# A change to a kernel

A Trainium2 kernel in Tile. Each change is traced through the code before it is run; then its result is given, and at the end why.

## The inputs

From the reference program:

~~~python
D_MODEL = 1024
BATCH = 1
SEQ = 512
DEPTH = 2
GRID_W = 64
CTX_LEN = 256
A_GROUPS = 4
A_GROUP_DIM = 128
A_WIDTH = A_GROUPS * A_GROUP_DIM
B_WIDTH = 512
CONV_WIDTH = 31
CONV_PAD = (CONV_WIDTH - 1) // 2
AB_IN = A_WIDTH + 2 * B_WIDTH
AB_MIX = A_WIDTH + B_WIDTH
C_HEADS = 4
C_KV_HEADS = 2
C_GROUP = C_HEADS // C_KV_HEADS
C_HEAD_DIM = 128
C_WIDTH = C_HEADS * C_HEAD_DIM
C_KV_WIDTH = C_KV_HEADS * C_HEAD_DIM
D_HEADS = 4
D_NOPE = 128
D_ROPE = 64
D_V = 128
Q_LORA = 384
KV_LORA = 256
D_WIDTH = D_HEADS * D_V
CD_IN = C_WIDTH + 2 * C_KV_WIDTH + Q_LORA + KV_LORA + D_ROPE
CD_SPLITS = [C_WIDTH, C_WIDTH + C_KV_WIDTH, C_WIDTH + 2 * C_KV_WIDTH,
             C_WIDTH + 2 * C_KV_WIDTH + Q_LORA, C_WIDTH + 2 * C_KV_WIDTH + Q_LORA + KV_LORA]
CD_MIX = C_WIDTH + D_WIDTH
Q_BLOCK = 128
ROPE_THETA = 10000.0
N_GROUPS = 4
EXPERTS_PER_GROUP = 8
N_EXPERTS = N_GROUPS * EXPERTS_PER_GROUP
TOP_K = 2
EXPERT_FF = 512
EXPERT_BLOCK = 128
N_MOD = 6
RMS_EPS = 1e-6
~~~

The reference program's inputs, by name, type and shape:

~~~text
x: float32 [1, 512, 1024]
c: float32 [1, 1024]
ctx: float32 [1, 256, 1024]
c_ctx: float32 [1024]
mod_w: float32 [2, 1024, 6144]
mod_b: float32 [2, 6144]
norm_mix_g: float32 [2, 1024]
norm_ffn_g: float32 [2, 1024]
w_in_ab: float32 [1, 1024, 1536]
conv_w: float32 [1, 31, 512]
conv_b: float32 [1, 512]
conv_norm_g: float32 [1, 512]
w_out_ab: float32 [1, 1024, 1024]
w_in_cd: float32 [1, 1024, 1728]
q_norm_g: float32 [1, 128]
k_norm_g: float32 [1, 128]
cq_norm_g: float32 [1, 384]
ckv_norm_g: float32 [1, 256]
w_uq: float32 [1, 384, 768]
w_ukv: float32 [1, 256, 1024]
w_out_cd: float32 [1, 1024, 1024]
router_grp_w: float32 [2, 1024, 4]
router_grp_b: float32 [2, 4]
router_exp_w: float32 [2, 1024, 32]
router_exp_b: float32 [2, 32]
exp_w_gate: float32 [2, 32, 1024, 512]
exp_w_up: float32 [2, 32, 1024, 512]
exp_w_down: float32 [2, 32, 512, 1024]
final_norm_g: float32 [1024]
~~~

## The kernel

This version passes the check below. Parts that the changes do not touch are left out, as marked.

~~~python
import math
from contextlib import ExitStack
import concourse.bass as bass
import concourse.tile as tile
from concourse import mybir
F32 = mybir.dt.float32
F32R = mybir.dt.float32r
BF = mybir.dt.bfloat16
I32 = mybir.dt.int32
AF = mybir.ActivationFunctionType
ALU = mybir.AluOpType
AX = mybir.AxisListType
PSUM = bass.MemoryType.PSUM
P = 128
D = 1024
KD = D // P
# ... lines 17 to 35 left out
K_ID, K_IOTA, K_TRI, K_PRM, K_I64 = 0, 128, 896, 1024, 1280
NCST = 1408
# ... lines 38 to 47 left out
class Kern:
# ... lines 49 to 65 left out
    def split(self, pool, src, shape, tag, eng="v", lo_tag=None, dep=None):
# ... lines 67 to 69 left out
        i = nc.scalar.activation(hi, src, AF.Copy)
        if dep is not None:
            self.after(i, dep.ins.name)
        if eng == "v":
            nc.vector.tensor_tensor(lo, src, hi, op=ALU.subtract)
        else:
            nc.gpsimd.tensor_tensor(lo, src, hi, op=ALU.subtract)
# ... lines 77 to 83 left out
    def mm3(self, outs, lhs, rhss, start, stop):
        T = Pinned(self.tc, self.nc.tensor) if self.fixed else self.nc.tensor
# ... lines 86 to 93 left out
    def setup(self):
        nc, tc, A = self.nc, self.tc, self.A
        E = self.ctx.enter_context
        self.const = E(tc.tile_pool(name="const", bufs=1))
        self.psum = E(tc.tile_pool(name="psum", bufs=7, space=PSUM))
        self.psg = E(tc.tile_pool(name="psg", bufs=1, space=PSUM))
# ... lines 100 to 103 left out
        for k in range(KD):
            t = c.tile([P, NT], F32, name=f"xt{k}")
# ... lines 106 to 115 left out
        nc.vector.memset(self.eps, EPS * (D // P))
# ... lines 117 to 121 left out
        self.cst = c.tile([P, NCST], F32, name="cst")
        self.ident = self.cst[:, K_ID:K_ID + P]
# ... lines 124 to 126 left out
        dp = self.ctx.enter_context(tc.tile_pool(name="dram", bufs=1, space=bass.MemoryType.DRAM))
        self.h2d = [dp.tile([NT, D], F32, name="h2d0"), dp.tile([NX, D], F32, name="h2d1")]
    def load_cst(self):
        self.tc.keep_in_program_order(self.nc.sync.dma_start(out=self.cst, in_=self.A["cst"]))
        self.nc.vector.tensor_copy(self.tri, self.cst[:, K_TRI:K_TRI + P])
# ... lines 132 to 134 left out
    def mod_seq(self, pools, lvs, kc):
# ... lines 136 to 138 left out
        for s in range(0, len(q) + kc, kc):
            new = []
            for i, (l, v, k) in enumerate(q[s:s + kc]):
                pool, tag = pools[i % len(pools)]
                w = pool.tile([P, D], F32, name=self.nm("mw"), tag=tag)
# ... lines 144 to 173 left out
    def mod_vec_g(self, pool, l, v):
        po = self.ps(True)
        for k in range(KD):
            w = pool.tile([P, D], F32, name=self.nm("mw"), tag="stg")
# ... lines 178 to 217 left out
    def rstd(self, *a):
        g = self.rstd_g(*a)
        while True:
            try:
                next(g)
            except StopIteration as e:
                return e.value
# ... lines 225 to 235 left out
    def norm_split(self, pool, tag, r, a, sh, segs, ks=range(KD), hp=None, htag=None):
# ... lines 237 to 239 left out
        for k in [*ks, None]:
            if k is not None:
# ... lines 242 to 244 left out
                for v, (o, w) in enumerate(segs):
                    s = slice(o, o + w)
# ... lines 247 to 249 left out
            for lo_, t_, s, bias, hi_ in todo:
                nc.vector.scalar_tensor_tensor(lo_[:, s], t_[:, s], bias, hi_[:, s], op0=ALU.add, op1=ALU.subtract)
            if k is not None:
                todo = [(lo, t, slice(o, o + w), sh[:, k, v:v + 1], hi) for v, (o, w) in enumerate(segs)]
# ... lines 254 to 277 left out
    def phase_a(self):
        nc, tc, A = self.nc, self.tc, self.A
        rt = ExitStack()
        rtp = rt.enter_context(tc.tile_pool(name="rtA", bufs=8, side="right"))
        stg = rt.enter_context(tc.tile_pool(name="stgA", bufs=4, side="right"))
        wsp = rt.enter_context(tc.tile_pool(name="wspA", bufs=6, side="right"))
        with ExitStack() as es:
            E = es.enter_context
            self.small = E(tc.tile_pool(name="smallA", bufs=2))
            mwp = E(tc.tile_pool(name="mwA", bufs=2))
            uf = E(tc.tile_pool(name="ufA", bufs=3))
            up = E(tc.tile_pool(name="upA", bufs=1))
            act = E(tc.tile_pool(name="actA", bufs=16))
            r = self.rstd(act, "a3", self.XT, SEG, D)
# ... lines 292 to 299 left out
            def head(q):
                po = self.ps(True)
                t = slice(2 * q, 2 * q + 2)
# ... lines 303 to 363 left out
            for c in range(4):
# ... lines 365 to 376 left out
                u = up.tile([P, LP], F32, name=f"u{c}", tag="u", bufs=4)
# ... lines 378 to 382 left out
            for gp in range(2):
                for mm in range(2):
# ... lines 385 to 387 left out
                    for p, (o, w) in zip(ps, SEG):
                        nc.scalar.activation(hi[:, o:o + w], p[:, :w], AF.Copy)
                        nc.vector.tensor_tensor(lo[:, o:o + w], p[:, :w], hi[:, o:o + w], op=ALU.subtract)
# ... lines 391 to 405 left out
            for g in range(4):
# ... lines 407 to 410 left out
                for tp in range(3):
                    po = self.ps()
                    for tt in range(2):
                        s = slice((2 * tp + tt) * P, (2 * tp + tt + 1) * P)
# ... lines 415 to 417 left out
                    nc.scalar.activation(o2, p2, AF.Copy)
                    nc.vector.tensor_tensor(ul[:, 2 * tp:2 * tp + 2, :], p2, o2, op=ALU.subtract)
                pp, pq, pc = self.ps(), self.ps(), self.ps()
                for t in range(4):
                    for q, po in enumerate((pp, pq)):
                        cs = slice(128 * q, 128 * q + 128)
                        ts = slice(258 * q, 258 * q + 258)
                        self.mm3([po[:, :258]], (uh[:, t, cs], ul[:, t, cs]), [(CX[t][0][:, ts], CX[t][1][:, ts])], t == 0, t == 3)
                for t in range(2):
                    for q in range(2):
                        cs = slice(128 * q, 128 * q + 128)
                        ts = slice(256 * q, 256 * q + 256)
                        self.mm3([pc[:, :256]], (uh[:, 4 + t, cs], ul[:, 4 + t, cs]), [(CC[t][0][:, ts], CC[t][1][:, ts])], t == 0 and q == 0, t == 1 and q == 1)
                qs = self.small.tile([P, 258], F32, name=self.nm("qs"), tag="qs")
                nc.scalar.activation(qs, pq[:, :258], AF.Copy)
                y = act.tile([P, NT], F32, name=self.nm("yf"), tag="a3")
                nc.vector.tensor_tensor(y[:, 0:257], pp[:, 0:257], qs[:, 0:257], op=ALU.subtract)
                nc.vector.tensor_tensor(y[:, 511:256:-1], pp[:, 1:256], qs[:, 1:256], op=ALU.add)
                nc.scalar.activation(y[:, NX:NT], pc[:, :256], AF.Copy)
# ... lines 437 to 445 left out
            for c in range(4):
                u, cw = us[c], convw[:, c, :]
                acc = act.tile([P, LO], F32, name=f"cv{c}", tag="a3c", bufs=4)
# ... lines 449 to 476 left out
    def rstd_fin(self, pool, tag, pss, segs, dim):
# ... lines 478 to 481 left out
        for p, (o, w) in zip(pss, segs):
            s = slice(o, o + w)
# ... lines 484 to 489 left out
    def phase_c(self, pss):
        nc, tc, A = self.nc, self.tc, self.A
        V, S, T = nc.vector, nc.scalar, nc.tensor
        rt = ExitStack()
        rtp = rt.enter_context(tc.tile_pool(name="rtC", bufs=8, side="right"))
        stg = rt.enter_context(tc.tile_pool(name="stgC", bufs=3, side="right"))
        wsp = rt.enter_context(tc.tile_pool(name="wspC", bufs=6, side="right"))
        with ExitStack() as es:
            E = es.enter_context
            pool = lambda n, b: E(tc.tile_pool(name=n, bufs=b, reuse_waits="tile"))
# ... lines 500 to 503 left out
            def wload(name, o, shape, dep=None):
                n = math.prod(shape)
                raw = stg.tile([P, n], F32, name=self.nm("wc"), tag="stg")
# ... lines 507 to 510 left out
            ahead = {i: wload("w_cd", i * D, (KD, P), self.squared) for i in order[:1]}
            a1 = self.mod_scale(1, 1, C_MIXG)
            r = self.rstd_fin(a3, "a3", pss, SEG, D)
            ended = self.ended
            for i in order[1:3]:
                ahead[i] = wload("w_cd", i * D, (KD, P), ended[0])
# ... lines 517 to 520 left out
            def proj(i, segs):
                wh, wl = ahead.pop(i) if i in ahead else wload("w_cd", i * D, (KD, P))
# ... lines 523 to 528 left out
            def grab(pool, tag, pss, segs):
                n = segs[-1][0] + segs[-1][1]
                t = pool.tile([P, n], F32, name=self.nm("gr"), tag=tag)
                for p, (o, w) in zip(pss, segs):
                    S.activation(t[:, o:o + w], p[:, :w], AF.Copy)
                return t
            def norm_g(pool, tag, xs, segs, dim, gcol, more=0):
                r = yield from self.rstd_g(pool, tag, xs, segs, dim, more)
                for i, x in enumerate(xs):
# ... lines 538 to 549 left out
            def values_g(kts, w_of, src, out):
                for tp in range(3):
                    po = self.ps(True)
                    for tt in range(2):
                        s = slice((2 * tp + tt) * P, (2 * tp + tt + 1) * P)
# ... lines 555 to 557 left out
                    vh = one.tile([P, 512], F32R, name=self.nm("vh"), tag="v", bufs=8)
                    vl = one.tile([P, 512], F32R, name=self.nm("vl"), tag="v", bufs=8)
                    S.activation(vh, po, AF.Copy)
                    V.tensor_tensor(vl, po, vh, op=ALU.subtract)
# ... lines 562 to 567 left out
            def score_unit(u):
                q = slice(P * u["qt"], P * u["qt"] + P)
# ... lines 570 to 574 left out
                st = self.small.tile([P, 8], F32, name=self.nm("st"), tag="st", bufs=4)
# ... lines 576 to 579 left out
                for i, (p, (o, w)) in enumerate(zip(pss, SEG)):
                    S.activation(pr[:, o:o + w], p[:, :w], AF.Exp, bias=st[:, 2:3], scale=u["scale"], accum_out=st[:, 3 + i:4 + i])
# ... lines 582 to 587 left out
            def trans_unit(u):
                q2 = u["qt"] % 2
                hv = u["half"]
# ... lines 591 to 594 left out
                for b in range(2):
# ... lines 596 to 601 left out
                    S.activation(dst, pv, AF.Copy)
                    V.tensor_tensor(hv["ptl"][b][:, :, P * q2:P * q2 + P], pv, dst, op=ALU.subtract)
            def value_unit(u):
                hv, out, qh = u["half"], u["out"], u["qt"] // 2
# ... lines 606 to 614 left out
                cs = slice(256 * qh, 256 * qh + 256)
                S.activation(oh[:, cs], po[:, :256], AF.Copy)
                V.tensor_tensor(ol[:, cs], po[:, :256], oh[:, cs], op=ALU.subtract)
            def units(qs, ks, vs, vc, scale, out, pool):
                us, half = [], None
                for qt in range(4):
                    if qt % 2 == 0:
                        half = {}
                    us.append(dict(qs=qs, ks=ks, vs=vs, vc=vc, scale=scale, out=out, pool=pool, qt=qt, half=half))
# ... lines 624 to 635 left out
            hd = lambda h: slice(P * h, P * h + P)
# ... lines 637 to 667 left out
            wv = [wload("w_v", q * D, (4, 256)) for q in range(2)]
# ... lines 669 to 701 left out
            def mla_kn(h):
# ... lines 703 to 711 left out
                for p, (o, w) in zip(pss, SEG):
                    S.activation(nh[:, o:o + w], p[:, :w], AF.Copy)
                    V.tensor_tensor(nl[:, o:o + w], p[:, :w], nh[:, o:o + w], op=ALU.subtract)
# ... lines 715 to 727 left out
            for i in range(35):
# ... lines 729 to 733 left out
                elif i < 32:
                    h = (i - 16) // 4
                    if i % 4 == 0:
                        m = MH[h]
                        rows = slice(64 * (h % 2), 64 * (h % 2) + 64)
                        us = units([m["QN"], m["QR"]], [m["KN"], (C["KR"][0][rows], C["KR"][1][rows])], m["VD"], hd(h % 2), 192 ** -0.5, OM[h], (rtp, "rt"))
# ... lines 740 to 747 left out
    def moe(self, l, segs, outp, rt, last=False):
        nc, tc, A = self.nc, self.tc, self.A
        V, S, T, G = nc.vector, nc.scalar, nc.tensor, nc.gpsimd
# ... lines 751 to 756 left out
        with ExitStack() as es:
            E = es.enter_context
            ring = E(tc.tile_pool(name=f"ring{l}", bufs=7, reuse_waits="tile"))
            wp = E(tc.tile_pool(name=f"moep{l}", bufs=1, reuse_waits="tile"))
# ... lines 761 to 763 left out
            def keep(shape, dt=F32, tag=None, bufs=1, q=0):
                nm = self.nm("mk")
                if tag is None:
                    return wp.tile([P] + list(shape), dt, name=nm, tag=nm)
                if shared[0] is not None:
                    if (tag, q) not in shared[0]:
                        shared[0][tag, q] = wk.tile([P] + list(shape), dt, name=nm, tag=tag, bufs=bufs)
                    return shared[0][tag, q]
                return wk.tile([P] + list(shape), dt, name=nm, tag=tag, bufs=bufs)
# ... lines 773 to 786 left out
            zb = keep([256], BF)
# ... lines 788 to 806 left out
            def logit_shift():
# ... lines 808 to 816 left out
                diag(G, da[0], a2[:, :, 0])
                if nv == 1:
                    dsh[0] = sm(KD, P)
                    diag(G, dsh[0], sh2[:, :, 0])
# ... lines 821 to 823 left out
            def load_parts():
                for e in range(NE):
                    for h in range(3):
                        a = slot() if len(lq) % 8 != 6 else spare[0].tile([P, 4096], F32, name=self.nm("ring"), tag="ring")
                        src = A["gu"][l, e, h] if h < 2 else A["dn"][l, e]
                        for c in ((slice(0, 2048), slice(2048, 4096)) if 3 * e + h >= 3 * NE - 2 else (slice(0, 4096),)):
# ... lines 830 to 842 left out
            def stats(k):
                for t_ in range(nt):
                    T.matmul(G3[:, t_, 0:36], self.XT[k][:, P * t_:P * t_ + P], rwa[vt(t_)][:, k, :], start=False, stop=False)
                if k == 0:
                    S.activation(ssum, self.XT[k][:, :n], AF.Square)
                else:
                    S.activation(sqb, self.XT[k][:, :n], AF.Square)
# ... lines 850 to 859 left out
            spare.append(E(tc.tile_pool(name=f"ringx{l}", bufs=1, reuse_waits="tile")))
            wk = E(tc.tile_pool(name=f"moew{l}", bufs=1, reuse_waits="tile"))
            xg = wk.tile([P, D], F32, name="xg")
            xs = wk.tile([P, D], F32, name="xs")
            k3 = lambda t: t.rearrange("p (k c) -> p k c", k=KD)
            V, S, T, G = (Pinned(tc, e) for e in (nc.vector, nc.scalar, nc.tensor, nc.gpsimd))
            if nv == 2:
                da[1], dsh[0], dsh[1] = (k3(t) for t in (xg, xs, keep([D], tag="y3", bufs=3)))
                for t, c in ((dsh[0], sh2[:, :, 0]), (dsh[1], sh2[:, :, 1]), (da[1], a2[:, :, 1])):
                    diag(G, t, c)
            else:
                G.memset(xs, 0.0)
                G.memset(xg, 0.0)
# ... lines 873 to 876 left out
            shr = [keep([D], tag="xt", bufs=2) for _ in range(nv)]
            def shift_rows(v, hh):
                po = self.ps()
                T.matmul(po, self.ones, dsh[v][:, 4 * hh:4 * hh + 4, :].rearrange("p k c -> p (k c)"), start=True, stop=True)
                return lambda: S.activation(shr[v][:, 512 * hh:512 * hh + 512], po, AF.Copy)
            tms = {}
            def token_major(t_):
                tm = keep([D], tag="y3", bufs=3)
# ... lines 885 to 892 left out
            def evac(t_, hh, X):
                tm, pos_, done = tms[t_]
                cs_ = slice(512 * hh, 512 * hh + 512)
                if X is G:
                    S.activation(tm[:, cs_], pos_[hh], AF.Copy, scale=r[:, t_:t_ + 1])
                    G.tensor_tensor(tm[:, cs_], tm[:, cs_], shr[vt(t_)][:, cs_], op=ALU.add)
                else:
                    V.scalar_tensor_tensor(tm[:, cs_], pos_[hh], r[:, t_:t_ + 1], shr[vt(t_)][:, cs_], op0=ALU.mult, op1=ALU.add)
# ... lines 901 to 911 left out
            V.tensor_scalar(u, G3[:, :, 36], 1.0 / D, EPS, op0=ALU.mult, op1=ALU.add)
            S.activation(w, u, AF.Ln)
            S.activation(r, w, AF.Exp, scale=-0.5)
# ... lines 915 to 919 left out
            for hh in range(2):
                evac(0, hh, G)
# ... lines 922 to 927 left out
            for hh in range(2):
                evac(1, hh, G)
            if nv == 2:
# ... lines 931 to 933 left out
                evac(2, 1, G)
            else:
                for t_ in (2, 3):
                    token_major(t_)
                evac(2, 1, G)
# ... lines 939 to 942 left out
            def first_max(vals, w, c0, q):
                m = sm(nt)
                V.tensor_reduce(m, vals, axis=AX.X, op=ALU.max)
                V.tensor_tensor(q, vals, bc(m, w), op=ALU.is_equal)
# ... lines 947 to 949 left out
                V.tensor_tensor(q, q, bc(qm, w), op=ALU.is_equal)
# ... lines 951 to 964 left out
            O = keep([2, nt, 32], tag="xto")
# ... lines 966 to 969 left out
            ob = keep([nt, 32], BF)
            V.tensor_tensor(ob, O[:, 0], O[:, 1], op=ALU.add)
            RH = keep([2, nt, 160], BF)
            for q in range(2):
                G.tensor_tensor(RH[:, q, :, 0:32], O[:, q], bc(self.cols[:, C_TOK:C_TOK + nt], 32), op=ALU.mult)
                G.tensor_tensor(RH[:, q, :, 32:64], O[:, q], bc(self.cols[:, C_TKL:C_TKL + nt], 32), op=ALU.mult)
# ... lines 976 to 984 left out
            for t_ in range(3, nt):
                if nv == 2:
                    token_major(t_)
                    evac(t_, 1, G)
# ... lines 989 to 1001 left out
            x2 = sm(2, nt * 32)
            Of = O.rearrange("p k t e -> p k (t e)")
            rk = sm(2 * nt)
            V.tensor_tensor(x2, pr[:, :32 * nt][:, None, :].to_broadcast([P, 2, 32 * nt]), Of, op=ALU.mult)
            V.tensor_reduce(rk, x2.rearrange("p k (t e) -> p (k t) e", e=32), axis=AX.X, op=ALU.add)
            ck = sm(2 * nt)
            O3 = O.rearrange("p k t e -> p (k t) e")
            x3 = x2.rearrange("p k (t e) -> p (k t) e", e=32)
            evac(3, 0, V)
            if nv == 1:
                evac(3, 1, V)
            V.tensor_tensor(x3, O3, capf[:, None, :].to_broadcast([P, 2 * nt, 32]), op=ALU.mult)
            V.tensor_reduce(ck, x3, axis=AX.X, op=ALU.add)
            rs = keep([2 * nt])
            V.tensor_tensor(rs, rk, ck, op=ALU.subtract)
            pos = sm(2 * nt)
            big = sm(2 * nt)
            if nv == 2:
                evac(4, 0, V)
            V.tensor_tensor(pos, rk, sgn, op=ALU.mult)
            V.tensor_tensor(pos, pos, base, op=ALU.add)
            V.tensor_scalar(big, rs, 0.0, 4096.0, op0=ALU.is_ge, op1=ALU.mult)
            V.tensor_tensor(pos, pos, big, op=ALU.add)
            if nv == 2:
                evac(5, 0, V)
            oh = []
            for q in range(2):
                x = keep([nt, P], BF, tag="Sx", bufs=2)
                V.tensor_tensor(x, self.cst[:, K_IOTA:K_IOTA + P][:, None, :].to_broadcast([P, nt, P]), bc(pos[:, nt * q:nt * q + nt], P), op=ALU.is_equal)
                oh.append(x)
            def placed(c):
                po = self.ps()
                for q in range(2):
                    for t_ in range(nt):
                        T.matmul(po[:, :c.stop - c.start], oh[q][:, t_, :], RH[:, q, t_, c], start=t_ == 0 and q == 0, stop=t_ == nt - 1 and q == 1)
                return po
            pb = placed(slice(0, 64))
            idf, idi = keep([16]), keep([16], I32)
            V.tensor_reduce(idf, pb[:, 0:64].rearrange("p (h a b) -> p a h b", h=2, b=2), axis=AX.XY, op=ALU.add)
            V.tensor_scalar(idf, idf, -1.0, None, op0=ALU.add)
            V.tensor_copy(idi, idf)
            def gather(pr_):
                return G.indirect_dma_start(
                    out=xg, out_offset=None, in_=h2d,
                    in_offset=bass.IndirectOffsetOnAxis(ap=idi[:, pr_:pr_ + 1], axis=0),
                    bounds_check=n - 1, oob_is_err=False)
            gather(0)
            if nv == 1:
                eng[0] = G
                load(2)
                eng[0] = nc.sync
            ge = sm(nt, 4)
            V.tensor_tensor(ge, Gl, bc(gm, 4), op=ALU.subtract)
            S.activation(ge, ge, AF.Exp)
            ex = sm(nt)
            V.tensor_tensor(ex, m2, m1, op=ALU.subtract)
            S.activation(ex, ex, AF.Exp)
            gs = sm(nt)
            V.tensor_reduce(gs, ge, axis=AX.X, op=ALU.add)
            ww, wl = sm(2, nt), sm(2, nt)
            V.scalar_tensor_tensor(ww[:, 0], ex, 1.0, gs, op0=ALU.add, op1=ALU.mult)
            V.reciprocal(ww[:, 0], ww[:, 0])
            V.tensor_tensor(ww[:, 1], ww[:, 0], ex, op=ALU.mult)
            wb = keep([3, 2, nt], BF)
            for j, (a, b) in enumerate(((ww, wl), (wl, ww), (ww, None))):
                V.tensor_copy(wb[:, j], a)
                if b is not None:
                    V.tensor_tensor(b, a, wb[:, j], op=ALU.subtract)
            for j in range(3):
                for q in range(2):
                    V.tensor_tensor(RH[:, q, :, 64 + 32 * j:96 + 32 * j], O[:, q], bc(wb[:, j, q], 32), op=ALU.mult)
            third = lambda ap: ap.rearrange("p (j e) -> p e j", j=3)
            pb = placed(slice(64, 160))
            tb = keep([32])
            V.tensor_reduce(tb, third(pb[:, 0:96]), axis=AX.X, op=ALU.add)
            wd = keep([2, 32])
            def slot_weights():
                for q in range(2):
                    pw = self.ps()
                    T.matmul(pw[:, :32], self.cst[:, K_PRM + P * q:K_PRM + P * q + P], tb, start=True, stop=True)
# ... lines 1082 to 1088 stand in the diff
            V.tensor_tensor(bm, ov[:, :, None].to_broadcast([P, 32, 12]), ccol(C_BLK, 12, 32), op=ALU.is_gt)
            V.tensor_reduce(nbf[:, 0], bm, axis=AX.X, op=ALU.add)
            V.tensor_tensor(nbf[:, 1], cnt, capf, op=ALU.min)
# ... lines 1092 to 1098 stand in the diff
            self.whole = False
            rsk = rs.rearrange("p (k t) -> p k t", k=2)
            def spill_ids(cur, c):
                pq = self.ps()
                for q in range(2):
                    d = rsk[:, q]
                    if cur is not None:
                        d = keep([nt], tag="rd")
                        V.tensor_scalar(d, rsk[:, q], cur, None, op0=ALU.subtract)
                    x = keep([nt, P], BF, tag="Sx", bufs=2)
                    V.tensor_tensor(x, self.cst[:, K_I64:K_I64 + P][:, None, :].to_broadcast([P, nt, P]), bc(d, P), op=ALU.is_equal)
                    for t_ in range(nt):
                        r_ = RH[:, q, t_, :][:, c]
                        T.matmul(pq[:, :r_.shape[-1]], x[:, t_, :], r_, start=q == 0 and t_ == 0, stop=q == 1 and t_ == nt - 1)
                return pq
            def spill_cols(f, i, pq, w):
                V.tensor_reduce(f[:, 0], pq[:, 0:2 * w].rearrange("p (h e) -> p e h", h=2), axis=AX.X, op=ALU.add)
                V.tensor_scalar(f[:, 0], f[:, 0], -1.0, None, op0=ALU.add)
                V.tensor_copy(i, f[:, 0])
                V.tensor_reduce(f[:, 1], third(pq[:, 2 * w:5 * w]), axis=AX.X, op=ALU.add)
            sf, si = keep([2, 32]), keep([32], I32)
            def spill_table():
                spill_cols(sf, si, spill_ids(None, slice(0, 160)), 32)
            def spill_first():
                for e in range(2):
                    with tc.If(value(0, e, 12) > 0):
                        spill_gather(e, si[:, e:e + 1])
            def weights(e):
                a = lq[3 * e:3 * e + 3]
                return ([g.rearrange("p (k c f) -> p k c f", k=4, c=2) for g in a[:2]], a[2].rearrange("p (k d) -> p k d", k=4))
            after = []
            def xpose(src, rows, tag, bufs):
                np_ = rows.stop - rows.start
                xt = keep([KD, np_], tag=tag, bufs=bufs)
                for hh in range(2):
                    po = self.ps()
                    for q in range(4):
                        k = 4 * hh + q
                        T.transpose(po[:, np_ * q:np_ * q + np_], src[rows, P * k:P * k + P], self.ident[rows, rows])
                    dst = xt[:, 4 * hh:4 * hh + 4, :]
                    sv = po[:, :4 * np_].rearrange("p (q c) -> p q c", q=4)
                    if hh:
                        V.tensor_copy(dst, sv)
                    else:
                        S.activation(dst, sv, AF.Copy)
                return xt
            def gate_up(W, xt, s, wcol, mid=None, own=False):
                po = self.bank() if own else self.ps()
                for k in range(KD):
                    if mid and k == KD // 2:
                        mid()
                    for c in range(2):
                        i = T.matmul(po[64 * c:64 * c + 64, :], xt[:, k, s], W[0][k // 4][:, k % 4, c, :], start=k == 0, stop=k == KD - 1)
                        if own and k == 0 and after:
                            self.after(i, after[-1])
                sg = keep([256], tag="sg")
                S.activation(sg, po[:, :256], AF.Silu)
                h = keep([256], tag="h")
                V.scalar_tensor_tensor(h, sg, wcol, po[:, 256:], op0=ALU.mult, op1=ALU.mult)
                return h
            def down(W, h, mid=None):
                po = self.ps()
                for b in range(2):
                    T.transpose(po[:, P * b:P * b + P], h[:, P * b:P * b + P], self.ident)
                ht = keep([2, P], tag="ht")
                S.activation(ht, po[:, :256].rearrange("p (b c) -> p b c", b=2), AF.Copy)
                if mid:
                    mid()
                pd = self.ps()
                for kt in range(4):
                    for dh in range(2):
                        i = T.matmul(pd[64 * dh:64 * dh + 64, :], ht[:, kt % 2, 64 * (kt // 2):64 * (kt // 2) + 64],
                                     W[1][:, kt, 512 * dh:512 * dh + 512], start=kt == 0, stop=kt == 3)
                after.append(i.ins.name)
                return pd
            def place(dst, i, pd, add):
                for dh in range(2):
                    d, p = dst[64 * i:64 * i + 64, 512 * dh:512 * dh + 512], pd[64 * dh:64 * dh + 64, :]
                    if add:
                        V.tensor_tensor(d, p, d, op=ALU.add)
                    else:
                        S.activation(d, p, AF.Copy)
            def combine(ms, yh, yl, sel):
                for m in ms:
                    pss = [self.ps() for _ in segs]
                    for z, y in enumerate((yh, yl)):
                        for p, (o, w) in zip(pss, segs):
                            T.matmul(p[:, :w], y(m), sel(m)[:, o:o + w], start=z == 0, stop=z == 1)
                    for v, (p, (o, w)) in enumerate(zip(pss, segs)):
                        self.add_gated(m, p, o, w, gate, v)
            def spill_gather(e, ids):
                G.indirect_dma_start(
# ... lines 1191 to 1218 stand in the diff
                for p, (o, w) in zip(pss, segs):
                    T.matmul(p[:, :w], self.ones, self.eps.to_broadcast([P, w]), start=True, stop=False)
                def total(k, stop=False):
                    for p, (o, w) in zip(pss, segs):
                        T.matmul(p[:, :w], self.ones, sqs[k][:, o:o + w], start=False, stop=stop)
                for m in range(KD):
                    combine([m], *pend)
                    self.squared = S.activation(sqs[m], self.XT[m][:, :n], AF.Square)
                    if m in (1, 3, 5):
                        G.tensor_tensor(sqs[m], sqs[m], sqs[m - 1], op=ALU.add)
                V.tensor_tensor(sqs[7], sqs[7], sqs[6], op=ALU.add)
                total(1)
                total(3)
                total(5)
                total(7, True)
                if not last:
                    po = self.ps(True)
                    for k in range(KD):
                        self.mod_mm(po, early[k], k, KD, pin=True)
                    self.held = po
                return pss
            def finish(r):
                res = [slot(), slot()]
                res = [t[:, 512 * q:512 * q + 512] for t in res for q in range(4)]
                for m in (3, 6):
                    S.activation(res[m], self.XT[m][:, :n], AF.Copy, scale=self.cols[:, C_FING + m:C_FING + m + 1])
                rb = self.rstd_fin(ring, "ring", r, segs, D)
                for m in range(KD):
                    o = res[m]
                    if m in (3, 6):
                        G.tensor_tensor(o, o, rb, op=ALU.mult)
                    else:
                        V.scalar_tensor_tensor(o, self.XT[m][:, :n], self.cols[:, C_FING + m:C_FING + m + 1], rb, op0=ALU.mult, op1=ALU.mult)
                    nc.sync.dma_start(out=self.out[m], in_=o)
# ... lines 1253 to 1268 stand in the diff
                shared[0] = None
            xts = {0: xpose(xg, slice(0, P), "xt", 2)}
            gather(1)
            pend = None
            for pr_ in range(16):
                y = keep([D], tag="y3", bufs=3)
                G.memset(y[64:128], 0.0)
                for i in range(2):
                    e = 2 * pr_ + i
                    load(3 if e else 1)
                    if e == NE - 1 and not last:
                        early = []
                        for q in range(2):
                            a = slot()
                            for j in range(2):
                                pin(nc.sync.dma_start(out=a[:, 2048 * j:2048 * j + 2048].rearrange("p (k n) -> p k n", k=2), in_=A["modw"][1, 2, 2 * q + j]))
                            early += [a[:, D * k:D * k + D] for k in range(4)]
                    W = weights(e)
                    hooks = [None] * 3
                    if e == 0:
                        hooks = [slot_weights, None, spill_table]
                    elif i == 0:
                        hooks = [(lambda q=q: combine(q, *pend)) for q in (range(3), range(3, 6), range(6, KD))]
                    h = gate_up(W, xts[pr_], half(i), wd[:, i, e:e + 1], hooks[0], True)
                    if hooks[1]:
                        hooks[1]()
                    if i == 1 and pr_ + 1 < 16:
                        xts[pr_ + 1] = xpose(xg, slice(0, P), "xt", 2)
# ... lines 1297 to 1307 stand in the diff
                    V.tensor_tensor(yl[:, cs_], y[:, cs_], yh[:, cs_], op=ALU.subtract)
                sel = keep([n], F32R, tag="S")
                V.tensor_scalar(sel, self.cst[:, K_IOTA:K_IOTA + n], idf[:, pr_:pr_ + 1], None, op0=ALU.is_equal)
                mc = lambda m: slice(P * m, P * m + P)
                pend = ((lambda m, a=yh: a[:, mc(m)]), (lambda m, a=yl: a[:, mc(m)]), (lambda m, a=sel: a))
            self.exp_set()
            r = token_rstd()
            if last:
                finish(r)
            self.whole = True
            return r
def layout(i):
    import numpy as np
    f = lambda a: np.ascontiguousarray(np.asarray(a))
    kp = lambda w: np.asarray(w).reshape(KD, P, -1)
    A = {}
    xc = np.concatenate([np.asarray(i["x"])[0], np.asarray(i["ctx"])[0]], 0)
    A["xT"] = f(xc.T.reshape(KD, P, NT))
    A["cc"] = f(np.stack([np.asarray(i["c"])[0], np.asarray(i["c_ctx"])], -1).reshape(KD, P, 2).transpose(1, 0, 2))
    mw = np.asarray(i["mod_w"]).reshape(2, 4, 2, P, 6, D)
    A["modw"] = f(mw.transpose(0, 4, 1, 3, 2, 5))
    A["modh"] = f(mw[0, :, :, :, 0:2].reshape(KD, P, 2, 4, 256).transpose(3, 1, 0, 2, 4).reshape(4, P, KD, 512))
    A["modb"] = f(np.asarray(i["mod_b"]).reshape(2, 48, P).transpose(2, 0, 1))
    colT = lambda v: np.asarray(v).reshape(-1, P).T
    cols = np.zeros((P, NCOL), np.float32)
    cols[:, C_MIXG:C_MIXG + 16] = colT(i["norm_mix_g"])
    cols[:, C_FFNG:C_FFNG + 16] = colT(i["norm_ffn_g"])
    cols[:, C_FING:C_FING + 8] = colT(i["final_norm_g"])
    cols[:, C_CONVB:C_CONVB + 4] = colT(i["conv_b"])
    cols[:, C_CONVG:C_CONVG + 4] = colT(i["conv_norm_g"])
    tok1 = np.arange(6)[None, :] * P + np.arange(P)[:, None] + 1
    cols[:, C_TOK:C_TOK + 6] = tok1 // 16 * 16
    cols[:, C_TKL:C_TKL + 6] = tok1 % 16
    cols[:, C_G4:C_G4 + 4] = 4 - np.arange(4)
    cols[:, C_E8:C_E8 + 8] = 8 - np.arange(8)
    cols[:, C_ODD:C_ODD + 8] = 127 * (np.arange(8) % 2)
    cols[:, C_BLK:C_BLK + 12] = 64 * np.arange(12)
    A["cols"] = cols
    cst = np.zeros((P, NCST), np.float32)
    ar = np.arange(P)
    cst[:, K_ID:K_ID + P] = np.eye(P)
    cst[:, K_IOTA:K_IOTA + NT] = np.arange(NT)
    cst[:, K_TRI:K_TRI + P] = ar[:, None] < ar[None, :]
    for h in range(2):
        cst[:, K_PRM + P * h:K_PRM + P * h + P] = ar[:, None] == ar[None, :] % 64 + 64 * h
    cst[:, K_I64:K_I64 + P] = ar[None, :] % 64
    A["cst"] = cst
    rw = np.zeros((2, P, KD + 1, 36), np.float32)
    rw[:, :, :KD, 0:32] = np.asarray(i["router_exp_w"]).reshape(2, KD, P, 32).transpose(0, 2, 1, 3)
    rw[:, :, :KD, 32:36] = np.asarray(i["router_grp_w"]).reshape(2, KD, P, 4).transpose(0, 2, 1, 3)
    rw[:, 0, KD, 0:32] = np.asarray(i["router_exp_b"])
    rw[:, 0, KD, 32:36] = np.asarray(i["router_grp_b"])
    A["rw"] = f(rw.reshape(2, P, 36 * (KD + 1)))
    W = np.asarray(i["w_in_cd"])[0]
    ev = np.concatenate([np.arange(0, P, 2), np.arange(1, P, 2)])
    ev64 = np.concatenate([np.arange(0, 64, 2), np.arange(1, 64, 2)])
    q, k, v, cq, ckv, kr = np.split(W, [512, 768, 1024, 1408, 1664], 1)
    q = q.reshape(D, 4, P)[:, :, ev].reshape(D, 512)
    k = k.reshape(D, 2, P)[:, :, ev].reshape(D, 256)
    kr = kr[:, ev64]
    Wm = np.concatenate([k, q, cq, ckv, kr, kr], 1)
    A["w_cd"] = f(Wm.reshape(KD, P, 12, P).transpose(1, 2, 0, 3).reshape(P, 12 * D))
    A["w_v"] = f(v.reshape(KD, P, 256).transpose(1, 0, 2).reshape(P, KD * 256))
    uq = np.asarray(i["w_uq"])[0].reshape(384, 4, 192)
    um = np.concatenate([uq[:, :, :P].reshape(384, 512), uq[:, :, P:][:, :, ev64].reshape(384, 256)], 1)
    A["w_uq"] = f(um.reshape(3, P, 6, P).transpose(1, 2, 0, 3).reshape(P, 6 * 3 * P))
    uk = np.asarray(i["w_ukv"])[0].reshape(2, P, 4, 2, P)
    A["w_uk"] = f(uk[:, :, :, 0].transpose(1, 2, 0, 3).reshape(P, 4 * 2 * P))
    A["w_uv"] = f(uk[:, :, :, 1].reshape(2, P, 2, 256).transpose(1, 2, 0, 3).reshape(P, 2 * 2 * 256))
    w = np.asarray(i["w_out_cd"])[0].reshape(2, 4, P, 4, 2, P)
    A["w_oc"] = f(w.transpose(0, 3, 2, 4, 1, 5).reshape(2, 4, P, 2 * 4 * P))
    cols[:, C_QG] = np.asarray(i["q_norm_g"])[0][ev]
    cols[:, C_KG] = np.asarray(i["k_norm_g"])[0][ev]
    cols[:, C_CQG:C_CQG + 3] = colT(i["cq_norm_g"])
    cols[:, C_CKVG:C_CKVG + 2] = colT(i["ckv_norm_g"])
    tok = np.arange(NX)
    def rtab(dim):
        nf = dim // 4
        inv = np.float32(10000.0) ** (-np.arange(nf, dtype=np.float32) / np.float32(nf))
        ang = np.concatenate([(tok // 64).astype(np.float32)[:, None] * inv, (tok % 64).astype(np.float32)[:, None] * inv], -1)
# ... lines 1388 to 1396 left out
    A["dn"] = f(np.asarray(i["exp_w_down"]).reshape(2, NE, 4, P, D).transpose(0, 1, 3, 2, 4)).reshape(2, NE, P, 4096)
# ... lines 1398 to 1421 left out
def kernel(**inputs):
# ... lines 1423 to 1433 left out
    return np.ascontiguousarray(got.reshape(D, NX).T).reshape(1, NX, D)
~~~

## The check

Each version is built for the chip and then run in the instruction-level simulator with its race detector on. The run must end, and the outputs must be finite and agree with the reference within bounds. A version can fail by a data race, a semaphore race, a deadlock, NaN or inf, wrong values, a read of memory that it has not written, or a refusal by the build. The simulator fills memory that was never written with NaN and refuses most reads of bytes that still belong to an earlier tile. Tile gives a tile its slot at its first write; tiles of one tag take their slots in the order in which the code first writes them, while other ready work may be reordered; a deadlock over slots is found when the kernel is built.

## Change 1, to the kernel above

~~~diff
--- before.py
+++ after.py
@@ -1082,7 +1082,7 @@
                     V.tensor_copy(wd[:, q], pw[:, :32])
             cnt = keep([32])
             V.tensor_copy(cnt, pc[:, :32])
-            nbf = keep([3, 32])
+            nbf = keep([4, 32])
             ov = keep([32])
             V.tensor_tensor(ov, cnt, capf, op=ALU.subtract)
             bm = keep([32, 12], tag="S")
@@ -1092,7 +1092,10 @@
             V.tensor_scalar(nbf[:, 1], nbf[:, 1], 64.0, None, op0=ALU.is_gt)
             V.tensor_tensor(nbf[:, 2], nbf[:, 0], nbf[:, 1], op=ALU.add)
             V.tensor_tensor(nbf[:, 2, 0:30], nbf[:, 2, 0:30], nbf[:, 0, 2:32], op=ALU.add)
-            nbi = keep([3, 32], I32)
+            V.tensor_copy(nbf[:, 3, 0:1], nbf[:, 0, 0:1])
+            V.tensor_tensor(nbf[:, 3, 1:32], nbf[:, 0, 1:32], nbf[:, 0, 0:31], op=ALU.add)
+            V.tensor_tensor(nbf[:, 2, 1:32], nbf[:, 2, 1:32], nbf[:, 0, 0:31], op=ALU.add)
+            nbi = keep([4, 32], I32)
             V.tensor_copy(nbi, nbf)
             G.memset(hs[:, 0:1], 0.0)
             V, S, T, G = nc.vector, nc.scalar, Pinned(tc, nc.tensor), nc.gpsimd
@@ -1191,28 +1194,31 @@
                     out=xs[half(e % 2)], out_offset=None, in_=h2d,
                     in_offset=bass.IndirectOffsetOnAxis(ap=ids[0:64], axis=0),
                     bounds_check=n - 1, oob_is_err=False)
-            def spill_block(W, e, idc, wc):
-                so = keep([n], F32R, tag="S")
-                V.tensor_scalar(so, self.cst[:, K_IOTA:K_IOTA + n], idc, None, op0=ALU.is_equal)
-                xt = xpose(xs, half(e % 2), "xto", 1)
+            def spill_sel(so, h, idc):
+                V.tensor_scalar(so[h], self.cst[h, K_IOTA:K_IOTA + n], idc[h], None, op0=ALU.is_equal)
+            def spill_block(W, e, wc, yh, yl):
+                i = e % 2
+                xt = xpose(xs, half(i), "xto", 1)
                 pd = down(W, gate_up(W, xt, slice(0, 64), wc))
-                yh = keep([512], F32R, tag="y3", bufs=3)
-                yl = keep([512], F32R, tag="y3", bufs=3, q=1)
-                S.activation(yh, pd, AF.Copy)
-                V.tensor_tensor(yl, pd, yh, op=ALU.subtract)
-                rows = lambda m: slice(64 * (m // 4), 64 * (m // 4) + 64)
-                colz = lambda m: slice(P * (m % 4), P * (m % 4) + P)
-                combine(range(KD), lambda m: yh[rows(m), colz(m)], lambda m: yl[rows(m), colz(m)], lambda m: so[rows(m), :])
-            def spill_rest(e, W, blocks):
+                for dh in range(2):
+                    cs_, p = slice(512 * dh, 512 * dh + 512), pd[64 * dh:64 * dh + 64, :]
+                    S.activation(yh[half(i), cs_], p, AF.Copy)
+                    V.tensor_tensor(yl[half(i), cs_], p, yh[half(i), cs_], op=ALU.subtract)
+            def spill_combine(h, so, yh, yl):
+                combine(range(KD), lambda m: yh[h, P * m:P * m + P], lambda m: yl[h, P * m:P * m + P], lambda m: so[h, :])
+            def spill_rest(e, W, blocks, yh, yl):
                 cur = keep([1], tag="cur")
                 V.memset(cur, 0.0)
+                so = keep([n], F32R, tag="S")
                 with tc.For_i(0, blocks, 1):
                     V.tensor_scalar(cur, cur, 64.0, None, op0=ALU.add)
                     pq = spill_ids(cur, slice(e, 160, 32))
                     io, ii = keep([2, 1], tag="rio"), keep([1], I32, tag="rii")
                     spill_cols(io, ii, pq, 1)
                     spill_gather(e, ii)
-                    spill_block(W, e, io[:, 0], io[:, 1])
+                    spill_sel(so, half(e % 2), io[:, 0])
+                    spill_block(W, e, io[:, 1], yh, yl)
+                    spill_combine(half(e % 2), so, yh, yl)
             def token_rstd():
                 sqs = [t[:, n * q:n * q + n] for t in (slot(), slot()) for q in range(4)]
                 pss = [self.bank()] + [self.ps(True) for _ in segs[1:]]
@@ -1253,16 +1259,23 @@
             half = lambda i: slice(64 * i, 64 * i + 64)
             def value(q, e, hi):
                 return nc.values_load(nbi[0:1, q, e:e + 1], min_val=0, max_val=hi)
-            def overflow(e, i, W, xt, y):
+            def overflow(e, i, W, xt, y, yh, yl):
                 shared[0] = {}
-                with tc.If(value(2, e, 25) > 0):
+                with tc.If(value(2, e, 49) > 0):
                     with tc.If(value(1, e, 1) > 0):
                         place(y, 1 - i, down(W, gate_up(W, xt, half(1 - i), wd[:, 1 - i, e:e + 1])), i == 1)
                     r0 = value(0, e, 12)
                     with tc.If(r0 > 0):
-                        spill_block(W, e, sf[:, 0, e:e + 1], sf[:, 1, e:e + 1])
                         with tc.If(r0 > 1):
-                            spill_rest(e, W, r0 - 1)
+                            spill_rest(e, W, r0 - 1, yh, yl)
+                            spill_gather(e, si[:, e:e + 1])
+                        spill_block(W, e, sf[:, 1, e:e + 1], yh, yl)
+                    if i == 1:
+                        with tc.If(value(3, e, 24) > 0):
+                            so = keep([n], F32R, tag="S")
+                            for j in range(2):
+                                spill_sel(so, half(j), sf[:, 0, e - 1 + j:e + j])
+                            spill_combine(slice(0, P), so, yh, yl)
                     if e + 2 < NE:
                         with tc.If(value(0, e + 2, 12) > 0):
                             spill_gather(e, si[:, e + 2:e + 3])
@@ -1297,11 +1310,14 @@
                         if pr_ + 2 < 16:
                             gather(pr_ + 2)
                     place(y, i, down(W, h, hooks[2]), i == 1)
+                    if i == 0:
+                        yh = keep([D], F32R, tag="y3", bufs=3)
+                        yl = keep([D], F32R, tag="y3", bufs=3)
+                        for t in (yh, yl):
+                            G.memset(t.bitcast(F32), 0.0)
                     if e == 0:
                         spill_first()
-                    overflow(e, i, W, xts[pr_], y)
-                yh = keep([D], F32R, tag="y3", bufs=3)
-                yl = keep([D], F32R, tag="y3", bufs=3)
+                    overflow(e, i, W, xts[pr_], y, yh, yl)
                 for q in range(2 if pr_ == 15 else 1):
                     cs_ = slice(512 * q, 512 * q + 512) if pr_ == 15 else slice(0, D)
                     S.activation(yh[:, cs_], y[:, cs_], AF.Copy)
~~~

### Trace

1. Hunks in order.
 - Hunk 1: `nbf` goes from [3,32] to [4,32].
 - Hunk 2: three vector instructions fill `nbf[:, 3]` and add the left neighbour to `nbf[:, 2]`; `nbi` becomes [4,32].
 - Hunk 3: `spill_block` loses its selector and combine. It writes halves of the passed `yh`, `yl`. `spill_sel` and `spill_combine` are new. `spill_rest` owns `so` (tag "S") and combines per loop trip.
 - Hunk 4: `overflow` takes `yh`, `yl`, runs the later blocks first, gathers the first block again, and for the odd expert combines both halves under `value(3, e, 24) > 0`. The outer bound is 49.
 - Hunk 5: `yh`, `yl` (tag "y3", three slots) are created and zeroed after `place` at i == 0, instead of after both experts.

2. Counts. Let b[e] = `nbf[:,0,e]` and f[e] = `nbf[:,1,e]`. After the hunk, row 2 is b[e]+f[e]+b[e+2]+b[e-1], with the last two terms absent at the ends. Row 3 is b[0] at e=0, otherwise b[e]+b[e-1]. For e=1 row 3 is b[1]+b[0]; for e=31 it is b[31]+b[30]. Row 2 is at most 12+1+12+12 = 37, below 49; row 3 is at most 24. All 128 columns of `nbf` are written before `V.tensor_copy(nbi, nbf)`. The in-place add has an output identical to in0, so there is no shifted overlap. The second input is row 0, starting on the same partition. Rows 0 and 1 keep their meaning for `value(0,...)` and `value(1,...)`.

3. Can the outer If skip a pending combine? Take e=3 with b[3]=0, b[2]=1. Row 2 at 3 contains b[2]=1, so the block is entered. `r0 > 0` is false and row 3 is 1, so the combine runs. For e=4 with b[3]=1 the block is entered needlessly, but each inner If guards its own work. Nothing is lost.

4. Slots of "y3". Pair 0: `y` takes one slot; `yh`, `yl` take the two others once the earlier `tm` tiles are done. Pair 1: `y` is first written by `G.memset(y[64:128])` and follows the release of pair 0's `y`, whose last readers are the copies into `yh` and `yl`. Pair 0's `yh`, `yl` are read through `pend` by three hooks: m 0..2 inside `gate_up`, 3..5 after it, 6..7 through `place(y, i, down(W, h, hooks[2]), i == 1)`. The new memsets come after that call. Does anything before those hooks need the new tiles? No: at i == 0 they are first named after `place`. The removed spill tiles also came out of "y3"; without them the branch asks for no fourth tile. The same holds at pair 15, whose split copies follow the loop over i.

5. `shared[0]`. `yh = keep(...)` outside the branch must not come from the dictionary. Each `overflow` ends with `shared[0] = None`, and the first pair starts with it clear, so `yh` and `yl` are two distinct tiles although both use q=0. The old inner pair needed q=1; these do not.

6. Who writes each byte read by the combine? `G.memset(t.bitcast(F32), 0.0)` covers all 128 partitions and 1024 columns of both tiles. `spill_block` for expert e overwrites `half(e % 2)`, both 512-column pieces. Case b[2]=1, b[3]=0: rows 0..63 hold data, rows 64..127 zeros. Case reversed: the zeros are below. `so` has both halves written by `for j in range(2)`. An expert without spill has ids 0-1 = -1, which match no iota value. No NaN rows enter.

7. Numbers of a block. `K_I64` is ar % 64 along the free dimension, so output rows p and p+64 of `spill_ids` both hold slot p % 64. Hence `sf[64:128]` repeats `sf[0:64]`, and `idc[h]` is right for either half. `xpose(xs, half(i), ...)` yields 64 token columns. `down` puts the token in pd row 64·dh + t, columns 512·dh onward of the model dimension. The copy sends `pd[64*dh:...]` to `yh[half(i), 512*dh:...]`, so row 64·i + t holds all 1024 columns. `yh[h, P*m:P*m+P]` is then channel block m, which is what `add_gated(m, ...)` expects. Contraction is over 64 or 128 rows, with `so` on the same partitions.

8. b[e]=3, e even. `r0 > 1`: `spill_rest` runs two trips, cur = 64 and 128. Each gathers into `xs[half(0)]`, rewrites `so[0:64]`, rewrites `yh[0:64]`, and combines only rows 0..63. Afterwards `xs` holds block 2, and `spill_gather(e, si[:, e:e + 1])` restores block 0. Rows whose id is -1 may keep finite older rows, but their weight is zero and they match no selector. `spill_block` rewrites `yh[0:64]` with block 0, and the odd expert's combine uses `sf`, again block 0. Every block is added once. With r0 = 1 the gather two experts earlier (or `spill_first`) supplies `xs`. The next gather for e+2 comes later in the code, so its write follows the transpose reads by the tracked tile accesses.

9. Operands. Activation reads PSUM from partition 0 or 64 and writes SBUF at 0 or 64; `place` makes the same partition move. The subtraction has one PSUM input and one SBUF input, so neither the limit of one PSUM tensor input nor the Trainium skill's VectorE hang condition (two SBUF inputs in different quadrants) is touched. `spill_sel` has input, scalar and output in the same half. The gpsimd memset is on SBUF. Matmuls at rows 64..127 go to `self.ps()` tiles of their own, each group from one row tile, so two row tiles do not share a live bank.

10. Tag "S" has one slot. `so` at i == 0 comes after the hooks that read the previous `sel`; at i == 1 it comes before the current `sel`. In one `overflow` the dictionary gives the same tile to `spill_rest` and to the pair combine. Does first use inside an inner If, then use in a sibling, matter? `sg`, `h` and `ht` already span the sibling Ifs of `value(1)` and `r0`. For `xto` and `so` the first write may now lie in the loop with a later write outside it. Each later use rewrites what it reads, so a skipped loop leaves no unwritten byte. How the builder places a tile whose first write is in such a loop is not printed.

11. The memset writes F32 through a bitcast into tiles matmuls read as F32R. Zero is unchanged by rounding, so values are safe. Whether the build demands an F32R writer for such operands is not shown; the Trainium skill does not say. It is the main remaining doubt about a refusal.

12. gpsimd order: the `yh` memset waits for PE reads of the old pair, the last of them in hooks of the same expert. Those hooks need no later gpsimd instruction in the printed lines (`add_gated` is left out). No cycle appears. Space grows by 128 bytes each for `nbf` and `nbi`, which is small.

13. Weighing: no value, slot or ordering fault was found. The riskiest new access is the pair combine reading all 128 rows of `yh`/`yl` when only one expert spilled; `G.memset(t.bitcast(F32), 0.0)` closes it. The remaining risks are a build refusal over the bitcast memset, then slot handling of `xto`/`so` across the loop. The forecast is a pass.

Verdict before the run: it passes the check (chance of passing: 70 in 100).

### Result

The version passed the check.

## Why change 1 passed

A near version read memory that it had not written, or went out of bounds:

~~~text
RuntimeError: Attempt to read data for sbuf tensor mk_433_2977 (id: 360) accessed memory that's partially uninitialized
~~~

From that version to this one:

~~~diff
--- before.py
+++ after.py
@@ -1093,4 +1093,5 @@
             V.tensor_tensor(nbf[:, 2], nbf[:, 0], nbf[:, 1], op=ALU.add)
             V.tensor_tensor(nbf[:, 2, 0:30], nbf[:, 2, 0:30], nbf[:, 0, 2:32], op=ALU.add)
+            V.tensor_copy(nbf[:, 3, 0:1], nbf[:, 0, 0:1])
             V.tensor_tensor(nbf[:, 3, 1:32], nbf[:, 0, 1:32], nbf[:, 0, 0:31], op=ALU.add)
             V.tensor_tensor(nbf[:, 2, 1:32], nbf[:, 2, 1:32], nbf[:, 0, 0:31], op=ALU.add)
@@ -1314,5 +1315,5 @@
                         yl = keep([D], F32R, tag="y3", bufs=3)
                         for t in (yh, yl):
-                            G.tensor_copy(t, y)
+                            G.memset(t.bitcast(F32), 0.0)
                     if e == 0:
                         spill_first()
~~~

The easiest place to break is row 3 of `nbf`. `nbf = keep([4, 32])` arrives unwritten, and `V.tensor_tensor(nbf[:, 3, 1:32], ...)` writes only 31 of that row's 32 columns, because expert 0 has no left neighbour. `V.tensor_copy(nbi, nbf)` then reads all 128 columns. `V.tensor_copy(nbf[:, 3, 0:1], nbf[:, 0, 0:1])` supplies the missing one.

The near version lacks that line, and its run stopped on a read of `mk_433_2977`, "partially uninitialized". The `mk` name comes from `keep`. The message names no reader; likely it is the copy into `nbi`.

The other differing line, `G.tensor_copy(t, y)`, does not explain the message. At that point `G.memset(y[64:128], 0.0)` has written rows 64 to 127, and `place` at i == 0 has written both 512-column halves of rows 0 to 63. `G.memset(t.bitcast(F32), 0.0)` is what covers `yh` and `yl` now.

The rule comes from the task's statement of the simulator and from the message: every byte that a `tensor_copy` reads must have been written, even if its result is never used. Row 3 is consulted only under `if i == 1`, so `value(3, 0, ...)` is never loaded. By the code, the missing column would steer no branch; a chip run of the near version was not run.

The trace in hindsight. Step 2 decided it: it counted all 128 columns of `nbf` as written before `V.tensor_copy(nbi, nbf)`. It did not quote the one-column copy that makes the count true. Step 6 correctly covered `yh` and `yl` with the memset. 

The pass settles, for this build and simulator, step 11's doubt about the F32 memset feeding F32R operands and step 10's doubt about `so` and `xto` being placed across the loop; whether the test's data took the spill branches is not shown. Step 5's "the first pair starts with it clear" rested on left-out lines, as did step 12's remark on `add_gated`.

To carry over. When a table gains a row computed from a shifted neighbour, check that the edge column is written too before any instruction reads the whole table, even if no later code uses that column.
